# A change to a kernel

A Trainium2 kernel in raw Bass. Each change is traced through the code before it is run; then its result is given, and at the end why.

## The inputs

From the reference program:

~~~python
D_MODEL = 2048
BATCH = 1
SEQ = 256
DEPTH = 1
MIX_WIDTH = D_MODEL
POOL_WIDTH = MIX_WIDTH // 2
POOL_WINDOWS = (2, 4, 8, 16)
POOL_GROUP = POOL_WIDTH // len(POOL_WINDOWS)
FOX_WIDTH = MIX_WIDTH - POOL_WIDTH
FOX_HEADS = 8
FOX_HEAD_DIM = FOX_WIDTH // FOX_HEADS
Q_BLOCK = 128
IN_COLS = POOL_WIDTH + 3 * FOX_WIDTH + FOX_HEADS
N_MEM = 256
XATTN_HEADS = 4
XATTN_HEAD_DIM = D_MODEL // XATTN_HEADS
PEER_HEADS = 8
PEER_KEYS = 128
PEER_EXPERTS = PEER_KEYS * PEER_KEYS
PEER_QUERY_DIM = 256
PEER_HALF = PEER_QUERY_DIM // 2
PEER_TOPK = 16
PEER_TOKEN_CHUNK = 128
EPS = 1e-6
kernel_name = "hymba_pool_fox_peer_layer"
_drawn_inputs = setup_inputs
def setup_inputs(seed: int = 0) -> dict:
    key = jax.random.key(seed)
    ks = jax.random.split(key, 24)
    n = jax.random.normal
    D = D_MODEL
    f32 = jnp.float32
    return {
        "x": n(ks[0], (BATCH, SEQ, D), f32),
        "mem": n(ks[1], (BATCH, N_MEM, D), f32),
        "mix_norm": 1.0 + 0.05 * n(ks[2], (DEPTH, D), f32),
        "w_in": n(ks[3], (DEPTH, D, IN_COLS), f32) * D ** -0.5,
        "b_forget": 3.0 + 0.1 * n(ks[4], (DEPTH, FOX_HEADS), f32),
        "pool_w": n(ks[5], (DEPTH, len(POOL_WINDOWS), POOL_GROUP, POOL_GROUP), f32) * POOL_GROUP ** -0.5,
        "pool_scale": 1.0 + 0.1 * n(ks[6], (DEPTH, POOL_WIDTH), f32),
        "w_out": n(ks[7], (DEPTH, MIX_WIDTH, D), f32) * MIX_WIDTH ** -0.5,
        "xattn_norm": 1.0 + 0.05 * n(ks[8], (DEPTH, D), f32),
        "mem_norm": 1.0 + 0.05 * n(ks[9], (DEPTH, D), f32),
        "xattn_wq": n(ks[10], (DEPTH, D, D), f32) * D ** -0.5,
        "xattn_wk": n(ks[11], (DEPTH, D, D), f32) * D ** -0.5,
        "xattn_wv": n(ks[12], (DEPTH, D, D), f32) * D ** -0.5,
        "xattn_wo": n(ks[13], (DEPTH, D, D), f32) * D ** -0.5,
        "peer_norm": 1.0 + 0.05 * n(ks[14], (DEPTH, D), f32),
        "peer_wq": n(ks[15], (DEPTH, D, PEER_HEADS * PEER_QUERY_DIM), f32) * D ** -0.5,
        "peer_sub_keys": n(ks[16], (DEPTH, PEER_HEADS, 2, PEER_KEYS, PEER_HALF), f32) * PEER_HALF ** -0.5,
        "peer_u": n(ks[17], (DEPTH, PEER_EXPERTS, D), f32) * D ** -0.5,
        "peer_v": n(ks[18], (DEPTH, PEER_EXPERTS, D), f32) * 0.3,
        "final_norm": 1.0 + 0.05 * n(ks[19], (D,), f32),
    }
def setup_inputs(seed=0):
    import zlib
    import numpy as np
    out = dict(_drawn_inputs(seed))
    spreads = {}
    factors = {'b_forget': 24.424, 'xattn_norm': 5.683, 'mem_norm': 4.429, 'peer_norm': 6.705}
    for name, (base, spread) in spreads.items():
        noise = np.random.default_rng([zlib.crc32(name.encode()), seed]).standard_normal(out[name].shape)
        drawn = base * np.exp(spread * noise) if base else spread * noise
        out[name] = __import__('jax').numpy.asarray(drawn.astype(out[name].dtype))
    for name, factor in factors.items():
        out[name] = (out[name] * factor).astype(out[name].dtype)
    return out
~~~

## The kernel

This version passes the check below. Parts that the changes do not touch are left out, as marked.

~~~python
import concourse.bass as bass
from concourse import mybir
from contextlib import ExitStack
class Steps:
    def __init__(self, engine, semaphore, passed=None):
        self.engine, self.semaphore, self.passed, self.n = engine, semaphore, passed, 0
    def __call__(self, instruction, apart=False):
        instruction.then_inc(self.semaphore, 1)
        self.n, self.steps = self.n + 1, self.steps + 1
        self.engine.wait_ge(self.semaphore, self.n)
        if apart:
            self.engine.sem_inc(self.passed, 1)
# ... lines 13 to 23 left out
):
    F32, F32R, BF16, U32 = mybir.dt.float32, mybir.dt.float32r, mybir.dt.bfloat16, mybir.dt.uint32
    ALU, ACT, AX = mybir.AluOpType, mybir.ActivationFunctionType, mybir.AxisListType
    P = 128
    S, D = x.shape[1], x.shape[2]
    TT = S // P
    KT = D // P
    PW = pool_scale.shape[1]
    FH = b_forget.shape[1]
    FD = (D - PW) // FH
# ... lines 34 to 36 left out
    XT = D // XH // P
    XSCALE, FSCALE = float(D // XH) ** -0.5, float(FD) ** -0.5
    PH = peer_sub_keys.shape[1]
    KEYS = peer_sub_keys.shape[3]
    TOP = 16
    EPS = 1e-6
    LOW, MASKED = -3.0e38, -1.0e30
    assert TT == 2 and FD == P and XT == 4 and KEYS == P and S == mem.shape[1]
    CW, KC = 512, 2
# ... lines 46 to 48 left out
    CT = CW // P
# ... lines 50 to 52 left out
    for name, cols in (("in", PW + 3 * (D - PW)), ("k", D), ("v", D), ("out", D), ("q", D), ("o", D), ("peer", D)):
        ITEMS[name] = (at, cols // CW)
        at += cols // CW
    LAST = at - 1
    T_IN = (PW + 2 * (D - PW)) // CW
# ... lines 58 to 61 left out
    KB = 1024
    at_h, at_t1, at_t2 = base, base + 16 * KB, base + 48 * KB
    at_k, at_v, at_f = base + 80 * KB, base + 96 * KB, base + 120 * KB
    at_raw, at_split, at_small = base + 140 * KB, base + 156 * KB, base + 188 * KB
    small = [at_small]
    def put(name, shape, dt, offset=None):
        size = 4 if dt != BF16 else 2
        for n in shape[1:]:
            size *= n
        if offset is None:
            offset, small[0] = small[0], small[0] + (size + 31) // 32 * 32
        return nc.alloc_sbuf_tensor_at(name, shape, dt, offset=offset)
    h = put("h", [P, TT, D], F32, at_h)
    t1_hi, t1_lo = put("t1_hi", [P, KT, S], F32R, at_t1), put("t1_lo", [P, KT, S], F32R, at_t1 + 16 * KB)
    t2_hi, t2_lo = put("t2_hi", [P, KT, S], F32R, at_t2), put("t2_lo", [P, KT, S], F32R, at_t2 + 16 * KB)
    raw = put("raw", [P, RING, KC, CW], F32, at_raw)
    SLOTS = 3 * RING
    praw = put("praw", [P, SLOTS, KC, CW], F32, at_raw)
    t2f = put("t2f", [P, KT, S], F32, at_t2)
    w_hi = put("w_hi", [P, RING, KC, CW], F32R, at_split)
    w_lo = put("w_lo", [P, RING, KC, CW], F32R, at_split + 16 * KB)
    poolw = put("poolw", [P, len(WINDOWS), GT, GT * P], F32, at_t2)
    inv = put("inv", [P, len(WINDOWS), S], F32, at_t2 + 8 * KB)
    diff = put("diff", [P, len(WINDOWS) * GT, S], F32, at_t2 + 12 * KB)
    sel = put("sel", [FH, FH, P], F32, at_t2 + 20 * KB)
    sel_r = put("sel_r", [FH, FH, P], F32R, at_t2 + 24 * KB)
    cum = put("cum", [FH, S], F32, at_t2 + 28 * KB)
    cum_hi = put("cum_hi", [FH, S], F32R, at_t2 + 29 * KB)
    cum_lo = put("cum_lo", [FH, S], F32R, at_t2 + 30 * KB)
    wf = put("wf", [P, KT, FH], F32, at_t2 + 31 * KB)
    wf_hi = put("wf_hi", [P, KT, P], F32R, at_f)
    wf_lo = put("wf_lo", [P, KT, P], F32R, at_f + 8 * KB)
    normed = put("normed", [P, TT, D], F32, at_k)
    memk = put("memk", [P, KT, S], F32, at_k)
    hn = put("hn", [P, TT, D], F32, at_k)
    foxT = put("foxT", [P, PW // P + 2 * FH, S], F32, at_v)
    memv = put("memv", [P, TT, D], F32, at_v)
    peer_gain = put("peer_gain", [P, D], F32, at_v)
    scores = put("scores", [P, TT, PH * 2 * KEYS], F32, at_v)
    skT = put("skT", [P, PH * 2, KEYS], F32, at_v + 16 * KB)
    foxv = put("foxv", [P, TT, FH * P], F32, at_f)
    foxs = put("foxs", [P, FH, 3 * P], F32, at_f + 8 * KB)
    pad = 16
    winA = put("winA", [P, GT, pad + S], F32, at_f + 8 * KB)
    winB = put("winB", [P, GT, pad + S], F32, at_f + 8 * KB + 2304)
    fz, fa, fe, fones = (put(n, [FH, S], F32, at_f + (16 + k) * KB) for k, n in enumerate(("fz", "fa", "fe", "fones")))
    hs = put("hs", [P, 2, TT, CW], F32, at_f)
    qs = put("qs", [P, 2, XT, S], F32, at_f)
    xp = put("xp", [P, XH, TT, S], F32, at_f + 8 * KB)
    xpT = put("xpT", [P, 2, TT, S], F32, at_f)
# ... lines 112 to 118 stand in the diff
    BATCHES = P // WB
    HS = TOP * PH
    v_parts = (put("v_low", [P, 2, D], F32, at_t2 + 16 * KB), put("v_high", [P, 2, D], F32, at_split + 16 * KB),
               put("v_more", [P, 2, D], F32, at_k), put("v_last", [P, 1, D], F32, at_f))
    u_parts = (u_ring, put("u_mid", [P, 2, D], F32, at_t2), put("u_high", [P, 1, D], F32, at_f))
    VS = 4
# ... lines 125 to 132 stand in the diff
    y_out = put("y_out", [P, TT, D], F32, at_t2 + 16 * KB)
    ident = put("ident", [P, P], F32)
    mask = put("mask", [P, 2 * P], F32)
    zeros = put("zeros", [P, CW], BF16)
    junk = put("junk", [P, 2, CW], BF16)
    NG = 4 * KT + PW // P
    gain_rows = put("gain_rows", [NG, P], F32)
    gains = put("gains", [P, NG], F32)
    G_MIX, G_MEM, G_X, G_PEER, G_POOL = 0, KT, 2 * KT, 3 * KT, 4 * KT
    bf = put("bf", [FH, 1], F32)
    warm = put("warm", [P, 1], F32)
    sq = put("sq", [P, TT, 4], F32)
    ss = put("ss", [P, TT], F32)
    rt = put("rt", [P, TT], F32)
    rstd = put("rstd", [P, TT], F32)
# ... lines 148 to 153 left out
    lists = put("lists", [P, 3, TT, HS], F32, small[0] - 3 * KB)
# ... lines 155 to 158 left out
    cur = put("cur", [P, 2, KEYS], F32, at_f + 8 * KB)
    rest = put("rest", [P, 2, KEYS], F32, at_f + 9 * KB)
    top = put("top", [P, 2, TOP], F32)
    top_at = put("top_at", [P, 2, TOP], U32)
    cand = put("cand", [P, TOP, TOP], F32, at_f + 10 * KB)
    cand_rest = put("cand_rest", [P, TOP, TOP], F32, at_f + 11 * KB)
# ... lines 165 to 167 left out
    hot = put("hot", [P, 2, TOP, TOP], F32, at_f + 12 * KB)
# ... lines 169 to 180 left out
    diag = put("diag", [P, 4, P], F32, at_f + 14 * KB)
# ... lines 182 to 185 left out
    with ExitStack() as ctx:
        acc = ctx.enter_context(nc.psum_tensor("acc", [P, 2, 2, CW], F32))
        misc = ctx.enter_context(nc.psum_tensor("misc", [P, 4, CW], F32))
# ... lines 189 to 191 left out
        sk_landed, pgain_landed, fgain_landed, out_landed = sem("sk_landed"), sem("pgain_landed"), sem("fgain_landed"), sem("out_landed")
# ... lines 193 to 213 left out
        late_landed = [sem(f"late_landed{s}") for s in range(V2S)]
# ... lines 215 to 217 left out
        dot_done, gelu_done, wts_ready, diag_ready, v_used = sem("dot_done"), sem("gelu_done"), sem("wts_ready"), sem("diag_ready"), sem("v_used")
        y_gained, y_rstd = sem("y_gained"), sem("y_rstd")
        y_done, y_added, y_squared, y_var, y_root, y_ready = sem("y_done"), sem("y_added"), sem("y_squared"), sem("y_var"), sem("y_root"), sem("y_ready")
        dve_step, act_step, pool_step, passed = sem("dve_step"), sem("act_step"), sem("pool_step"), sem("passed")
        x_squared, table_ready, zero_ready, v_added, y_scaled = sem("x_squared"), sem("table_ready"), sem("zero_ready"), sem("v_added"), sem("y_scaled")
# ... lines 223 to 226 left out
        HW = CW // 2
        WKC = KC * CW // HW
        FIRST = ITEMS["peer"][0]
        def head_chunk(slot, kt, col, width):
            at = kt * HW + col
            return slot[:, at // CW, at % CW:at % CW + width]
# ... lines 233 to 238 left out
        TILE0 = PH * TOP
        def v_slot(i):
            return v_parts[i // 2][:, i % 2, :]
# ... lines 242 to 250 left out
        def last_dot(slot):
            return max(n for n in range(GROUPS * TOP) if u_index(n) == slot)
        def scatters(p):
            if p < PH:
                return range(0)
            if p >= GROUPS - WHOLE:
                return range(BATCHES + 8 * (p - GROUPS + WHOLE), BATCHES + 8 * (p - GROUPS + WHOLE + 1))
            return range(min(3 * (p - PH), BATCHES), min(3 * (p - PH) + 3, BATCHES))
        def u_turn(n):
            if n < 2 * TOP:
# ... lines 261 to 268 stand in the diff
            if p < 2:
                return range(0)
            return range(8 * (p - 2), 8 * (p - 1)) if p < PH else range(48 + 10 * (p - PH), 58 + 10 * (p - PH))
        def score_batch(b):
            return (b * HW, HW) if b < 2 else ((b - 1) * CW, CW)
        @block.sync
        def _(sp):
            def item(n, w, i, first=False, chunks=range(CH)):
                for j in chunks:
                    if not (first and j < RING):
                        sp.wait_ge((lo_even, lo_odd)[j % 2], n * HALF + (j // 2 - 1))
                    sp.dma_start(raw[:, j % RING, :, :],
                                 w[:, j * KC:(j + 1) * KC, bass.ts(i, CW)]).then_inc(raw_landed[j % RING], 16)
            for t in range(TT):
                sp.dma_start(h[:, t, :], x[0, t * P:(t + 1) * P, :]).then_inc(x_landed[t], 16)
            n0, _ = ITEMS["in"]
            item(n0, w_in_r, 0, first=True, chunks=range(1))
            for v, r in ((mix_norm, G_MIX), (mem_norm, G_MEM), (xattn_norm, G_X), (peer_norm, G_PEER), (pool_scale, G_POOL)):
                v2 = v.rearrange("o (k p) -> (o k) p", p=P)
                sp.dma_start(gain_rows[r:r + v2.shape[0], :], v2).then_inc(small_landed, 16)
            item(n0, w_in_r, 0, first=True, chunks=range(1, CH))
            item(1, w_in_r, 1)
            sp.dma_start(wf[:, :, :], w_in_r[:, :, PW + 3 * FH * P:]).then_inc(gate_landed, 16)
            sp.dma_start(bf[:, :], b_forget.rearrange("o f -> f o")).then_inc(gate_landed, 16)
            item(2, w_in_r, 2)
            sp.dma_start(poolw[:, :, :, :], pool_w[0].rearrange("g (c p) d -> p g c d", p=P)).then_inc(pool_landed, 16)
            item(3, w_in_r, 3)
            sp.wait_ge(tr_ready, PAIRS)
            for t in range(TT):
                sp.dma_start(normed[:, t, :], mem[0, t * P:(t + 1) * P, :]).then_inc(mem_landed, 16)
            with sp.Fori(4, ITEMS["in"][1]) as i:
                item(i, w_in_r, i)
            for name, w in (("k", w_k_r), ("v", w_v_r), ("out", w_out_r), ("q", w_q_r)):
                n0, items = ITEMS[name]
                with sp.Fori(0, items) as i:
# ... lines 304 to 306 left out
            sp.wait_ge(xpT_done, XH)
            sp.dma_start(skraw[:, :, :], peer_sub_keys[0].rearrange("h c k d -> k (h c) d")).then_inc(sk_landed, 16)
            item(n0, w_o_r, 0, chunks=range(HALF, CH))
            sp.wait_ge(xo_done, 2 * XH)
            sp.dma_start(peer_gain[:, :], peer_norm[0:1, :].to_broadcast([P, D])).then_inc(pgain_landed, 16)
            with sp.Fori(1, items) as i:
                item(i + n0, w_o_r, i)
            n0, items = ITEMS["peer"]
            for c in range(PC):
                i, j, u = c // CH, c % CH, c % SLOTS
                if c < RING:
                    sp.wait_ge((lo_even, lo_odd)[u % 2], n0 * HALF + (u // 2 - 1))
                elif c < SLOTS:
                    sp.wait_ge(chunk_used, n0 * CH - HALF + (u % RING + 1))
                else:
                    sp.wait_ge(peer_used, c - SLOTS + 1)
                if i == 0:
                    kt = j % HALF * WKC
                    sp.dma_start(praw[:, u, :, :].rearrange("p k (a c) -> p (k a) c", c=HW),
                                 w_peer_r[:, kt:kt + WKC, j // HALF * HW:(j // HALF + 1) * HW]).then_inc(peer_landed[u], 16)
                else:
                    sp.dma_start(praw[:, u, :, :], w_peer_r[:, j * KC:(j + 1) * KC, i * CW:(i + 1) * CW]).then_inc(peer_landed[u], 16)
            for t in range(DENSE):
                if t < 3:
                    sp.wait_ge(dot_done, last_dot(t) + 1)
                else:
                    sp.wait_ge(tile_used, t - 2)
                sp.dma_start(u_ring[:, t % 3, :], v_rows[(FROM + t) * KEYS:(FROM + t + 1) * KEYS, :]).then_inc(tile_landed[t % 3], 16)
                if t == 8:
                    sp.wait_ge(dot_done, GROUPS * TOP)
                    sp.dma_start(final_gain[:, :], final_norm.rearrange("(o d) -> o d", o=1).to_broadcast([P, D])).then_inc(fgain_landed, 16)
            for c in range(TT):
                for half in range(2):
                    sp.wait_ge((y_scaled, y_ready)[half], c + 1)
                    cols = slice(half * D // 2, (half + 1) * D // 2)
                    sp.dma_start(out[0, c * P:(c + 1) * P, cols], y_out[:, c, cols]).then_inc(out_landed, 16)
            sp.wait_ge(out_landed, 16 * 2 * TT)
        @block.gpsimd
        def _(pool):
            step = Steps(pool, pool_step)
            step(nc.gpsimd.memset(ident[:, :], 0.0))
            nc.gpsimd.affine_select(out=ident[:, :], in_=ident[:, :], compare_op=ALU.not_equal, fill=1.0,
                                    base=0, pattern=[[-1, P]], channel_multiplier=1).then_inc(consts, 1)
            def low_parts(n, half, chunks=None):
                for j in chunks or range(half * HALF, half * HALF + HALF, 2):
                    pool.wait_ge(hi_done, n * CH + (j + 1))
                    nc.gpsimd.tensor_tensor(w_lo[:, j % RING, :, :], raw[:, j % RING, :, :],
                                            w_hi[:, j % RING, :, :].bitcast(F32), ALU.subtract).then_inc(lo_even, 1)
# ... lines 355 to 388 left out
            def gather_v(n, slot, landed):
                last = FROM * KEYS - 1 if n // TOP < GROUPS - WHOLE else KEYS * KEYS - 1
                nc.gpsimd.indirect_dma_start(
                    out=v_slot(slot), out_offset=None, in_=v_rows,
# ... lines 393 to 398 left out
            for p in range(1, GROUPS):
                pool.wait_ge(routed, p + 1)
                share = v_share(p)
                for k in range(TOP):
                    gather_u(p, k)
                    for n in share[k * len(share) // TOP:(k + 1) * len(share) // TOP]:
                        if n >= VS:
                            pool.wait_ge(v_used, n - VS + 1)
                        elif n == 2:
                            pool.wait_ge(peer_used, PC - CH)
# ... lines 409 to 415 stand in the diff
                    pool.wait_ge(v_used, TILE0 - VS + m + 1)
                else:
                    pool.wait_ge(dot_done, GROUPS * TOP)
                gather_v(TILE0 + m, m % V2S, late_landed[m % V2S])
        @block.scalar
        def _(act):
            def high_parts(n, half, first=False, chunks=None):
                for j in chunks or range(half * HALF, half * HALF + HALF):
                    act.wait_ge(raw_landed[j % RING], n * (2 * 16) + 16 * (j // RING + 1))
                    if not first:
                        act.wait_ge(chunk_used, n * CH + (j - RING + 1))
                    nc.scalar.activation(w_hi[:, j % RING, :, :], raw[:, j % RING, :, :], ACT.Copy).then_inc(hi_done, 1)
# ... lines 428 to 435 left out
            def pair_hi(pair, bank, hi, kt, gain):
                act.wait_ge(tr_ready, pair + 1)
                for kk in range(2):
                    ins = nc.scalar.activation(hi[:, bass.ds(kt + kk, 1), :], misc[:, bank, kk * S:(kk + 1) * S], ACT.Copy,
                                               scale=gains[:, bass.ds(kt + (gain + kk), 1)])
# ... lines 441 to 446 left out
            nc.scalar.activation(normed[:, 1, D // 2:], h[:, 1, D // 2:], ACT.Square, accum_out=sq[:, 1, 1:2]).then_inc(x_squared, 1)
# ... lines 448 to 450 left out
            nc.scalar.activation(normed[:, 1, 0:D // 2], h[:, 1, 0:D // 2], ACT.Copy, scale=rstd[:, 1:2]).then_inc(normed_ready[1], 1)
            high_parts(0, 0, first=True, chunks=range(1))
            act.wait_ge(gains_ready, 1)
            for p in range(PAIRS):
                pair_hi(PAIR0["x"] + p, p % 4, t1_hi, 2 * p, G_MIX)
                if p == 0:
                    nc.scalar.activation(normed[:, 1, D // 2:], h[:, 1, D // 2:], ACT.Copy, scale=rstd[:, 1:2]).then_inc(normed_ready[1], 1)
# ... lines 458 to 468 left out
            nc.scalar.activation(wf_hi[:, :, 0:FH], wf[:, :, :], ACT.Copy).then_inc(wf_hi_done, 1)
# ... lines 470 to 473 left out
            nc.scalar.activation(fe[:, :], fa[:, :], ACT.Exp, scale=-1.0).then_inc(act_step, 1)
# ... lines 475 to 477 left out
            for i in range(4):
                square_sums(lambda t: normed[:, t, i * CW:(i + 1) * CW], i, i, fresh=i == 0)
# ... lines 480 to 483 left out
            nc.scalar.activation(normed[:, 1, :], normed[:, 1, :], ACT.Copy, scale=rstd[:, 1:2]).then_inc(normed_ready[1], 1)
            high_parts(T_IN + 1, 1)
            high_parts(T_IN + 2, 0)
            for g in range(len(WINDOWS)):
                act.wait_ge(poolT_done, g + 1)
                for dt in range(GT):
                    col = G_POOL + g * GT + dt
                    ins = nc.scalar.activation(t1_hi[:, g * GT + dt, :], misc[:, g, dt * S:(dt + 1) * S], ACT.Copy,
                                               scale=gains[:, col:col + 1])
                ins.then_inc(tr_hi, 1)
            for p in range(PAIRS):
                act.wait_ge(tr_ready, PAIR0["mem"] + p + 1)
                for kk in range(2):
                    ins = nc.scalar.activation(t2_hi[:, 2 * p + kk, :], misc[:, p % 4, kk * S:(kk + 1) * S], ACT.Copy,
                                               scale=gains[:, G_MEM + 2 * p + kk:G_MEM + 2 * p + kk + 1])
# ... lines 499 to 503 left out
            for f in range(FH):
                if f == FH // 2:
                    high_parts(n0 + 1, 1)
                for t in range(TT):
                    part = foxs[:, f, t * P:(2 * t + 1) * P]
                    nc.scalar.activation(part, part, ACT.Exp, bias=fneg[:, f, t:t + 1], scale=FSCALE,
# ... lines 510 to 513 left out
            def fox_hi(f):
                act.wait_ge(fo_done, f + 1)
                nc.scalar.activation(t1_hi[:, PW // P + f, :], misc[:, 2 + f % 2, 0:S], ACT.Copy).then_inc(fo_hi, 1)
# ... lines 517 to 528 left out
            def residual_items(name, hi, gain, pair0, squares0):
                n0, items = ITEMS[name]
                for i in range(items):
# ... lines 532 to 537 left out
                    nc.scalar.activation(h[:, :, i * CW:(i + 1) * CW], hs[:, i % 2, :, :], ACT.Copy).then_inc(h_copied, 1)
                    square_sums(lambda t: hs[:, i % 2, t, :], i, i + squares0)
            def x_exps(i):
                q = i % 2
                for t in range(TT):
                    act.wait_ge(xneg_ready, i * TT + t + 1)
                    nc.scalar.activation(xp[:, i, t, :], misc[:, 2 * q + t, 0:S], ACT.Exp, bias=xneg[:, q, t:t + 1],
                                         scale=xfac[:, t:t + 1], accum_out=xsum[:, q, t:t + 1]).then_inc(xexp_done, 1)
# ... lines 546 to 556 left out
            for u in range(2 * XH):
                act.wait_ge(xo_done, u + 1)
                nc.scalar.activation(t1_hi[:, 2 * u:2 * u + 2, :], xo_bank(u).rearrange("p (a s) -> p a s", a=2),
                                     ACT.Copy).then_inc(xo_hi, 1)
# ... lines 561 to 563 left out
            root(4)
            def gate_exp(g):
                act.wait_ge(nbest_ready, g + 1)
                nc.scalar.activation(exps[:, :], best[:, :], ACT.Exp, bias=neg_best[:, 0:1],
                                     accum_out=exp_sum[:, 0:1]).then_inc(gexp_done, 1)
            def diagonals(ns):
                for n in ns:
                    act.wait_ge(wts_ready, n // TOP + 1)
                    if n >= 4:
                        act.wait_ge(v_used, n - 3)
# ... lines 574 to 580 stand in the diff
            def weights_T(b):
                c, t = b // BATCHES, b % BATCHES * WB
                act.wait_ge(wT_done, b + 1)
                nc.scalar.activation(wT[c][:, :, t:t + WB], acc[:, 0, b % 2, 0:WB * DENSE].rearrange("p (t x) -> p x t", x=DENSE),
                                     ACT.Copy).then_inc(wT_copied, 1)
            def gelu(g, q, c):
                act.wait_ge(dots_summed, g + 1)
                nc.scalar.activation(acts[:, q, :], dot_sums[:, q, :], ACT.Gelu, scale=rstd[:, c:c + 1]).then_inc(gelu_done, 1)
            def period(p):
# ... lines 590 to 595 left out
                        weights_T(b)
                gelu(p, p % 2, p // PH)
            def finish(c):
                for i in range(4):
                    act.wait_ge(y_added, 4 * c + i + 1)
                    if c or i >= 2:
                        act.wait_ge(y_squared, 4 * c + i - 1)
                    nc.scalar.activation(junk[:, i % 2, :], y_sum[:, c, i * CW:(i + 1) * CW], ACT.Square,
                                         accum_out=sq[:, c, i:i + 1]).then_inc(y_squared, 1)
                act.wait_ge(y_var, c + 1)
                nc.scalar.activation(rt[:, c:c + 1], ss[:, c:c + 1], ACT.Sqrt).then_inc(y_root, 1)
                act.wait_ge(y_rstd, c + 1)
                nc.scalar.activation(y_out[:, c, 0:D // 2], y_out[:, c, 0:D // 2], ACT.Copy, scale=rstd[:, c:c + 1]).then_inc(y_scaled, 1)
            def evacuate_queries(i):
                act.wait_ge(peer_used, i * CH + CH)
                if i >= 2:
                    act.wait_ge(ps_done, TT * i)
                if i == 0:
                    nc.scalar.activation(pq[:, 0, CT // 2:, :], acc[:, 1, 0, :].rearrange("p (c s) -> p c s", s=S), ACT.Copy).then_inc(acc_free, 1)
                    return
                nc.scalar.activation(pq[:, i % 2, :, :], acc[:, (i + 1) % 2, :, :].rearrange("p b (c s) -> p (b c) s", s=S),
                                     ACT.Copy).then_inc(acc_free, 1)
            def peer_scores(b):
                at, width = score_batch(b)
                act.wait_ge(rstd_ready, 4)
                for t in range(TT):
                    act.wait_ge(ps_done, b * TT + t + 1)
                    ins = nc.scalar.activation(scores[:, t, at:at + width], misc[:, 2 * (b % 2) + t, 0:width], ACT.Copy, scale=rstd[:, t:t + 1])
                ins.then_inc(scores_ready, 1)
            act.wait_ge(peer_used, HALF)
            nc.scalar.activation(pq[:, 0, 0:2, P:S], acc[:, 0, 1, 0:2 * P].rearrange("p (c s) -> p c s", s=P), ACT.Copy).then_inc(head_read, 1)
# ... lines 627 to 629 left out
            nc.scalar.activation(scores[:, 1, at:at + width], misc[:, 1, 0:width], ACT.Copy, scale=rstd[:, 1:2]).then_inc(second_scores, 1)
# ... lines 631 to 636 left out
            evacuate_queries(2)
            peer_scores(3)
            gelu(0, 0, 0)
            evacuate_queries(items - 1)
            peer_scores(items)
            gate_exp(2)
            gelu(1, 1, 0)
            gate_exp(3)
            for p in range(2, GROUPS):
# ... lines 646 to 655 stand in the diff
            step = Steps(dve, dve_step, passed=passed)
            def low_parts(n, half, chunks=None):
                for j in chunks or range(half * HALF + 1, half * HALF + HALF, 2):
                    dve.wait_ge(hi_done, n * CH + (j + 1))
                    nc.vector.tensor_tensor(w_lo[:, j % RING, :, :], raw[:, j % RING, :, :],
                                            w_hi[:, j % RING, :, :].bitcast(F32), ALU.subtract).then_inc(lo_odd, 1)
            def reciprocal_root(k, sums):
                if sums is not None:
                    dve.wait_ge(squares, sums)
                    step(nc.vector.tensor_reduce(ss[:, :], sq[:, :, :], AX.X, ALU.add))
                nc.vector.tensor_scalar(ss[:, :], ss[:, :], 1.0 / D, EPS, ALU.mult, ALU.add).then_inc(var_ready, 1)
                dve.wait_ge(root_ready, k)
                nc.vector.reciprocal(rstd[:, :], rt[:, :]).then_inc(rstd_ready, 1)
                dve.wait_ge(rstd_ready, k)
            def pair_lo(done, count, bank, hi, lo, kt, gain):
                dve.wait_ge(done, count)
                for kk in range(2):
                    ins = nc.vector.scalar_tensor_tensor(
                        lo[:, bass.ds(kt + kk, 1), :], misc[:, bank:bank + 1, kk * S:(kk + 1) * S],
                        gains[:, bass.ds(kt + (gain + kk), 1)], hi[:, bass.ds(kt + kk, 1), :].bitcast(F32),
                        ALU.mult, ALU.subtract)
# ... lines 677 to 691 left out
            step(nc.vector.tensor_tensor_reduce(out=normed[:, 1, 0:D // 2], in0=h[:, 1, 0:D // 2], in1=h[:, 1, 0:D // 2], scale=1.0, scalar=0.0,
                                                op0=ALU.mult, op1=ALU.add, accum_out=sq[:, 1, 0:1]))
# ... lines 694 to 696 left out
            for half in range(2):
                cols = slice(half * D // 2, (half + 1) * D // 2)
                nc.vector.tensor_scalar(normed[:, 0, cols], h[:, 0, cols], rstd[:, 0:1], None, ALU.mult).then_inc(normed_ready[0], 1)
# ... lines 700 to 729 left out
            nc.vector.scalar_tensor_tensor(fa[:, :], fz[:, :], -1.0, fz[:, :], ALU.mult, ALU.max).then_inc(fa_ready, 1)
            dve.wait_ge(fa_ready, 1)
            step(nc.vector.tensor_scalar(fz[:, :], fz[:, :], 0.0, None, ALU.min))
            def window_diff(g):
# ... lines 734 to 741 left out
                step(nc.vector.tensor_tensor(b[:, :, pad:], a[:, :, pad:], row, ALU.mult))
# ... lines 743 to 753 left out
            nc.vector.tensor_scalar(normed[:, 0, :], normed[:, 0, :], rstd[:, 0:1], None, ALU.mult).then_inc(normed_ready[0], 1)
            low_parts(T_IN + 1, 0, chunks=(1,))
            evacuate(T_IN, 0, foxv[:, :, 0:CW])
# ... lines 757 to 760 left out
            step(nc.vector.tensor_tensor_scan(fa[:, :], fones[:, :], fz[:, :], 0.0, ALU.mult, ALU.add))
            step(nc.vector.tensor_scalar(cum[:, :], fa[:, :], -1.0 / FSCALE, None, ALU.mult))
# ... lines 763 to 769 left out
            evacuate(T_IN + 1, 1, foxv[:, :, CW:2 * CW])
            low_parts(T_IN + 2, 0, chunks=(3,))
            dve.wait_ge(consts, 6)
            for f in range(FH):
                for t in range(TT):
                    u = f * TT + t
                    dve.wait_ge(qk_done, u + 1)
                    nc.vector.tensor_tensor_reduce(
                        out=foxs[:, f, t * P:(2 * t + 1) * P], in0=misc[:, u % 4, 0:(t + 1) * P], in1=mask[:, (1 - t) * P:2 * P],
                        scale=1.0, scalar=LOW, op0=ALU.add, op1=ALU.max, accum_out=fmax[:, f, t:t + 1]).then_inc(qk_read, 1)
            dve.wait_ge(qk_read, FH * TT)
            nc.vector.tensor_scalar(fneg[:, :, :], fmax[:, :, :], -FSCALE, None, ALU.mult).then_inc(fneg_ready, 1)
            for g in range(len(WINDOWS)):
                dve.wait_ge(tr_hi, PAIRS + g + 1)
                for dt in range(GT):
                    col = G_POOL + g * GT + dt
                    ins = nc.vector.scalar_tensor_tensor(
                        t1_lo[:, g * GT + dt, :], misc[:, g, dt * S:(dt + 1) * S], gains[:, col:col + 1],
                        t1_hi[:, g * GT + dt, :].bitcast(F32), ALU.mult, ALU.subtract)
# ... lines 789 to 802 left out
            for f in range(FH):
                for t in range(TT):
                    part = foxs[:, f, t * P:(2 * t + 1) * P]
                    ins = nc.vector.tensor_scalar(part, part, frec[:, f, t:t + 1], None, ALU.mult)
# ... lines 807 to 830 left out
            with dve.Fori(0, items // 2) as b:
                for q in range(2):
# ... lines 833 to 835 left out
                    evacuate(i + n0, q, memv[:, :, bass.ds(i * CW, CW)])
# ... lines 837 to 840 left out
            def residual_items(name, hi, lo, gain, pair0):
                n0, items = ITEMS[name]
                for i in range(items):
# ... lines 844 to 853 left out
                    nc.vector.tensor_tensor(hs[:, i % 2, :, :], acc[:, i % 2, :, :], h[:, :, i * CW:(i + 1) * CW],
# ... lines 855 to 857 left out
                    if name == "o":
                        dve.wait_ge(pgain_landed, 16)
                        dve.wait_ge(acc_free, n0 + i + 3)
                        step(nc.vector.tensor_tensor(hn[:, :, i * CW:(i + 1) * CW], hs[:, i % 2, :, :],
                                                     peer_gain[:, i * CW:(i + 1) * CW].unsqueeze(1).to_broadcast([P, TT, CW]), ALU.mult))
            def x_max(i):
                q = i % 2
                for t in range(TT):
                    dve.wait_ge(xs_done, i * TT + t + 1)
                    step(nc.vector.tensor_reduce(xmax[:, q, t:t + 1], misc[:, 2 * q + t, 0:S], AX.X, ALU.max))
                    nc.vector.tensor_scalar(xneg[:, q, t:t + 1], xmax[:, q, t:t + 1], xfac[:, t:t + 1], -1.0,
                                            ALU.mult, ALU.mult).then_inc(xneg_ready, 1)
            def x_norm(i):
                q = i % 2
                for t in range(TT):
                    dve.wait_ge(xexp_done, i * TT + t + 1)
                    step(nc.vector.reciprocal(xrec[:, q, t:t + 1], xsum[:, q, t:t + 1]))
                    nc.vector.tensor_scalar(xp[:, i, t, :], xp[:, i, t, :], xrec[:, q, t:t + 1], None,
                                            ALU.mult).then_inc(xp_ready, 1)
            residual_items("out", t2_hi, t2_lo, G_X, PAIR0["h1"])
            n0, items = ITEMS["q"]
            for i in range(items):
# ... lines 880 to 883 left out
                else:
                    turn_lo(PAIR0["h1"], ITEMS["out"][1] - 1, t2_hi, t2_lo, G_X)
                    reciprocal_root(3, 2 * 4 * TT)
                    step(nc.vector.tensor_scalar(xfac[:, :], rstd[:, :], XSCALE, None, ALU.mult))
# ... lines 888 to 914 left out
            nc.vector.tensor_scalar(scores[:, 0, at:at + width], misc[:, 0, 0:width], rstd[:, 0:1], None, ALU.mult).then_inc(first_scores, 1)
# ... lines 916 to 936 left out
            def route_experts(g):
                c = g // PH
                nc.vector.tensor_scalar(neg_best[:, :], best[:, 0:1], -1.0, None, ALU.mult).then_inc(nbest_ready, 1)
# ... lines 940 to 944 left out
                step(nc.vector.tensor_tensor(hot[:, :, :, :], hot[:, :, :, :],
                                             top_at[:, :, :].unsqueeze(2).to_broadcast([P, 2, TOP, TOP]), ALU.mult))
                at = slice(g % PH * TOP, (g % PH + 1) * TOP)
                step(nc.vector.tensor_reduce(lists[:, 0:2, c, at], hot[:, :, :, :], AX.X, ALU.add))
                nc.vector.scalar_tensor_tensor(idx[:, g, :], lists[:, 0, c, at], float(KEYS), lists[:, 1, c, at],
                                               ALU.mult, ALU.add).then_inc(routed, 1)
            def gates(g):
                dve.wait_ge(gexp_done, g + 1)
                step(nc.vector.reciprocal(exp_rec[:, :], exp_sum[:, :]))
                step(nc.vector.tensor_scalar(gate[:, g % 4, :], exps[:, :], exp_rec[:, 0:1], None, ALU.mult))
# ... lines 955 to 957 left out
            def weights(g):
                c, at = g // PH, slice(g % PH * TOP, (g % PH + 1) * TOP)
                dve.wait_ge(gelu_done, g + 1)
                step(nc.vector.tensor_tensor(lists[:, 2, c, at], acts[:, g % 2, :], gate[:, g % 4, :], ALU.mult))
                nc.vector.scalar_tensor_tensor(low_wts[:, g, :], lists[:, 0, c, at], float(FROM if g < GROUPS - WHOLE else KEYS), lists[:, 2, c, at],
                                               ALU.is_lt, ALU.mult).then_inc(wts_ready, 1)
            def take_lists(c):
                dve.wait_ge(lists_done, c + 1)
                rows = HS if c == 0 else HS - WHOLE * TOP
                step(nc.vector.tensor_copy(listsT[0:rows, :, :].rearrange("p a t -> p (a t)"), acc[0:rows, 1, 0, 0:3 * P]))
            def one_hots(b):
                t, q, rows = b % BATCHES * WB, b % 2, HS if b < BATCHES else HS - WHOLE * TOP
                if b >= 2:
                    dve.wait_ge(wT_done, b - 1)
                nc.vector.tensor_tensor(hotA[0:rows, q, :, :], listsT[0:rows, 1, t:t + WB].unsqueeze(2).to_broadcast([rows, WB, KEYS]),
                                        keys[0:rows, :].unsqueeze(1).to_broadcast([rows, WB, KEYS]), ALU.is_equal)
                step(nc.vector.tensor_tensor(hotB[0:rows, q, :, :], listsT[0:rows, 0, t:t + WB].unsqueeze(2).to_broadcast([rows, WB, DENSE]),
                                             keys[0:rows, FROM:].unsqueeze(1).to_broadcast([rows, WB, DENSE]), ALU.is_equal))
                nc.vector.tensor_tensor(hotB[0:rows, q, :, :], hotB[0:rows, q, :, :],
                                        listsT[0:rows, 2, t:t + WB].unsqueeze(2).to_broadcast([rows, WB, DENSE]),
                                        ALU.mult).then_inc(hot_ready, 1)
            def dot_products(g, q, c, ks, first=False):
                for k in ks:
# ... lines 981 to 984 left out
                    nc.vector.tensor_tensor_reduce(out=product[:, 0:D // 2], in0=u_slot(n)[:, 0:D // 2], in1=hn[:, c, 0:D // 2], scale=1.0, scalar=0.0,
                                                   op0=ALU.mult, op1=ALU.add, accum_out=dots[:, q, 0, k:k + 1])
                    nc.vector.tensor_tensor_reduce(out=product[:, D // 2:], in0=u_slot(n)[:, D // 2:], in1=hn[:, c, D // 2:], scale=1.0, scalar=0.0,
                                                   op0=ALU.mult, op1=ALU.add, accum_out=dots[:, q, 1, k:k + 1]).then_inc(dot_done, 1)
# ... lines 989 to 1010 left out
            def add_values(m):
                dve.wait_ge(late_landed[m % V2S], 16 * (m // V2S + 1))
                if m:
                    dve.wait_ge(v_added, added_before(m))
                nc.vector.scalar_tensor_tensor(y_sum[:, 1, :], v_slot(m % V2S), low_wts[:, PH + m // TOP, m % TOP:m % TOP + 1],
                                               (y_sum if m else h)[:, 1, :], ALU.mult, ALU.add).then_inc(v_added, 1)
            def finish(c):
                dve.wait_ge(y_done, c + 1)
                for i in range(4):
                    cols = slice(i * CW, (i + 1) * CW)
                    if c == 0:
                        ins = nc.vector.tensor_tensor(y_sum[:, c, cols], misc[:, i, :], h[:, c, cols], ALU.add)
                    else:
                        ins = nc.vector.tensor_tensor(y_sum[:, c, cols], acc[:, i // 2, i % 2, :], y_sum[:, c, cols], ALU.add)
                    ins.then_inc(y_added, 1)
                dve.wait_ge(fgain_landed, 16)
                dve.wait_ge(y_added, 4 * c + 4)
                step(nc.vector.tensor_tensor(y_out[:, c, 0:D // 2], y_sum[:, c, 0:D // 2], final_gain[:, 0:D // 2], ALU.mult))
                dve.wait_ge(y_squared, 4 * (c + 1))
                step(nc.vector.tensor_reduce(ss[:, c:c + 1], sq[:, c, :], AX.X, ALU.add))
                nc.vector.tensor_scalar(ss[:, c:c + 1], ss[:, c:c + 1], 1.0 / D, EPS, ALU.mult, ALU.add).then_inc(y_var, 1)
                dve.wait_ge(y_root, c + 1)
                nc.vector.reciprocal(rstd[:, c:c + 1], rt[:, c:c + 1]).then_inc(y_rstd, 1)
                dve.wait_ge(y_rstd, c + 1)
                nc.vector.scalar_tensor_tensor(y_out[:, c, D // 2:D], y_sum[:, c, D // 2:D], rstd[:, c:c + 1], final_gain[:, D // 2:D],
                                               ALU.mult, ALU.mult).then_inc(y_ready, 1)
            def route(g):
                route_keys(g)
                route_pairs(g)
                route_experts(g)
            route(0)
            dot_products(0, 0, 0, range(0, 4), first=True)
            gates(0)
            dot_products(0, 0, 0, range(4, 8))
            dve.wait_ge(scores_ready, 1)
            route(1)
            dot_products(0, 0, 0, range(8, TOP))
            sum_dots(0, 0)
            gates(1)
            dot_products(1, 1, 0, range(0, 8))
            weights(0)
            dot_products(1, 1, 0, range(8, AHEAD))
            dve.wait_ge(scores_ready, 2)
            route(2)
            gates(2)
            dot_products(1, 1, 0, range(AHEAD, TOP))
            sum_dots(1, 1)
            route(3)
            gates(3)
            for g in range(2, GROUPS):
# ... lines 1061 to 1070 stand in the diff
            def chunk_ready(n, j):
                pe.wait_ge((lo_even, lo_odd)[j % 2], n * HALF + (j // 2 + 1))
            def products(n, q, hi, lo, turned, between={}, ready=None):
                pe.wait_ge(acc_free, n + 1)
                for j in range(CH):
                    if ready is not None:
                        pe.wait_ge(ready[0], ready[1] + j + 1)
                    chunk_ready(n, j)
                    s = j % RING
                    for kk in range(KC):
# ... lines 1081 to 1273 left out
            def head_chunks(bank, half, j, cols):
                u, width = half * HALF + j, cols.stop - cols.start
                for kk in range(WKC):
                    kt = j * WKC + kk
                    for ct in range(2):
                        ins = nc.tensor.matmul(bank[:, ct * width:(ct + 1) * width], head_chunk(praw[:, u], kk, ct * P, P),
                                               t2f[:, kt, cols], start=kt == 0 and ct == 0,
# ... lines 1281 to 1322 left out
            query_item(2, HALF - 1)
            query_item(3, HALF - 1)
            p_scores(4)
            pe.wait_ge(scores_ready, items)
            low = [misc[:, n, :] for n in range(4)]
            high = [acc[:, n // 2, n % 2, :] for n in range(4)]
            def take_values(n):
                pe.wait_ge(v_landed[n % VS], 16 * (n // VS + 1))
                pe.wait_ge(diag_ready, n + 1)
                for i, o in enumerate(low):
# ... lines 1333 to 1344 stand in the diff
                    pe.wait_ge(wT_copied, BATCHES)
                rows = HS if c == 0 else HS - WHOLE * TOP
                for a in range(3):
                    ins = nc.tensor.transpose(acc[0:rows, 1, 0, a * P:(a + 1) * P], lists[:, a, c, 0:rows], ident[:, :])
                ins.then_inc(lists_done, 1)
            def scatter_weights(b):
                rows = HS if b < BATCHES else HS - WHOLE * TOP
                pe.wait_ge(hot_ready, b + 1)
                if b >= 2:
                    pe.wait_ge(wT_copied, b - 1)
                for t in range(WB):
                    ins = nc.tensor.matmul(acc[:, 0, b % 2, t * DENSE:(t + 1) * DENSE], hotA[0:rows, b % 2, t, :], hotB[0:rows, b % 2, t, :],
                                           start=True, stop=True)
# ... lines 1358 to 1364 stand in the diff
            for p in range(2, GROUPS):
                share, turns = v_share(p), scatters(p)
                if p == PH:
                    turn_lists(0)
                if p == GROUPS - WHOLE:
                    turn_lists(1)
                for i in range(10):
                    for n in share[i:i + 1]:
                        take_values(n)
                    for b in turns[i * len(turns) // 10:(i + 1) * len(turns) // 10]:
                        scatter_weights(b)
            pe.wait_ge(wT_copied, 2 * BATCHES)
            for t in range(DENSE):
                pe.wait_ge(tile_landed[t % 3], 16 * (t // 3 + 1))
# ... lines 1379 to 1390 stand in the diff
def kernel(**inputs):
    import numpy as _np
    import concourse.bacc as _bacc
    from concourse import mybir as _mybir
    from concourse.bass_utils import run_bass_kernel_spmd as _run
    nc = _bacc.Bacc("TRN2", target_bir_lowering=False, num_devices=1)
    arrays, args = {}, []
    for name in _INS:
        a = _np.ascontiguousarray(inputs[name])
# ... lines 1400 to 1407 left out
~~~

## The check

Each version is built for the chip and then run in the instruction-level simulator with its race detector on. The run must end, and the outputs must be finite and agree with the reference within bounds. A version can fail by a data race, a semaphore race, a deadlock, NaN or inf, wrong values, a read of memory that it has not written, or a refusal by the build. The simulator fills memory that was never written with NaN and refuses most reads of bytes that still belong to an earlier tile. The race detector takes semaphore waits and drains, with what follows from them, as order. Queue order serves between TensorE's matmuls and transposes, except in the row-tile case below; on another engine it does not order a compute instruction's write after an earlier compute instruction's read, whatever the distance. It also counts as data races, when nothing orders them, two engines on one PSUM bank and 32-partition quadrant, reads included; two matmuls from different row tiles of one tiling mode into one bank and quadrant; and two Pool instructions in which different Q7 cores both read or both write the same 16 partitions, the cores being counted from each operand's start partition. A wait on an engine's compute instruction covers its earlier compute instructions. Most reads of SBUF or PSUM bytes last written under another tensor's name are refused, padding included.

## Change 1, to the kernel above

~~~diff
--- before.py
+++ after.py
@@ -112,7 +112,7 @@
     skraw = put("skraw", [P, PH * 2, P], F32, at_f + 8 * KB)
     pq = put("pq", [P, 2, CT, S], F32, at_f)
     u_ring = put("u_ring", [P, 4, D], F32, at_t1)
-    DENSE = 40
+    DENSE = 48
     WHOLE = 2
     FROM = KEYS - DENSE
     WB = 8
@@ -125,8 +125,8 @@
     V2S = 7
     wT = (put("wT0", [P, DENSE, P], F32, at_raw), put("wT1", [P, DENSE, P], F32, at_v))
     final_gain = put("final_gain", [P, D], F32, at_t1 + 24 * KB)
-    hotB = put("hotB", [P, 2, WB, DENSE], F32, at_raw + 20 * KB)
-    listsT = put("listsT", [P, 3, P], F32, at_raw + 22 * KB + 512)
+    hotB = put("hotB", [P, 2, WB, DENSE], F32)
+    listsT = put("listsT", [P, 3, P], F32)
     hotA = put("hotA", [P, 2, WB, P], F32, at_raw + 24 * KB)
     product = put("product", [P, D], BF16, at_f + 16 * KB)
     y_sum = put("y_sum", [P, TT, D], F32, at_t2)
@@ -261,8 +261,11 @@
                 return n // 4 + 1
             turn = (n - 2 * TOP) // 7 + 1
             return turn if (n - 2 * TOP) % 7 >= 4 else turn + 2 * TOP // 4
+        LATE = TILE0 - TOP
         def by_pe(m):
-            return m % 16 == 11
+            return m >= LATE and m % 2 == 1
+        def late_turn(m):
+            return TILE0 + (m - LATE) // 2
         def added_before(m):
             return sum(not by_pe(i) for i in range(m))
         def v_share(p):
@@ -409,7 +412,7 @@
                         gather_v(n, n % VS, v_landed[n % VS])
             for m in range(TILE0):
                 if m >= V2S and by_pe(m - V2S):
-                    pool.wait_ge(v_used, TILE0 + (m - V2S) // 16 + 1)
+                    pool.wait_ge(v_used, late_turn(m - V2S) + 1)
                 elif m >= V2S:
                     pool.wait_ge(v_added, added_before(m - V2S + 1))
                 elif m < VS:
@@ -574,7 +577,7 @@
                     nc.scalar.activation(diag[:, n % 4, :], ident[:, :], ACT.Copy,
                                          scale=low_wts[:, n // TOP, n % TOP:n % TOP + 1]).then_inc(diag_ready, 1)
             def late_diagonal(m):
-                n = TILE0 + m // 16
+                n = late_turn(m)
                 act.wait_ge(v_used, n - 3)
                 nc.scalar.activation(diag[:, n % 4, :], ident[:, :], ACT.Copy,
                                      scale=low_wts[:, PH + m // TOP, m % TOP:m % TOP + 1]).then_inc(diag_ready, 1)
@@ -646,10 +649,10 @@
                 period(p)
             nc.scalar.activation(warm[:, :], zeros[:, 0:1], ACT.Sqrt).then_inc(table_ready, 1)
             act.wait_ge(wts_ready, GROUPS)
-            for m in range(TILE0):
-                if by_pe(m):
-                    late_diagonal(m)
-            finish(0)
+            for m in range(LATE + 1, TILE0, 2):
+                if m == LATE + 5:
+                    finish(0)
+                late_diagonal(m)
             finish(1)
         @block.vector
         def _(dve):
@@ -1061,10 +1064,11 @@
                 period(g)
             weights(GROUPS - 1)
             for m in range(TILE0):
+                if m == LATE:
+                    finish(0)
                 if not by_pe(m):
                     add_values(m)
             dve.wait_ge(v_added, added_before(TILE0))
-            finish(0)
             finish(1)
         @block.tensor
         def _(pe):
@@ -1333,12 +1337,12 @@
                     ins = nc.tensor.matmul(o, diag[:, n % 4, :], v_slot(n % VS)[:, i * CW:(i + 1) * CW], start=False, stop=False)
                 ins.then_inc(v_used, 1)
             def take_late(m):
-                n = TILE0 + m // 16
+                n = late_turn(m)
                 pe.wait_ge(late_landed[m % V2S], 16 * (m // V2S + 1))
                 pe.wait_ge(diag_ready, n + 1)
                 for i, o in enumerate(high):
-                    ins = nc.tensor.matmul(o, diag[:, n % 4, :], v_slot(m % V2S)[:, i * CW:(i + 1) * CW], start=False, stop=False)
-                ins.then_inc(v_used, 1)
+                    ins = nc.tensor.matmul(o, diag[:, n % 4, :], v_slot(m % V2S)[:, i * CW:(i + 1) * CW], start=False, stop=m == TILE0 - 1)
+                return ins
             def turn_lists(c):
                 pe.wait_ge(wts_ready, PH if c == 0 else GROUPS - WHOLE)
                 if c:
@@ -1358,7 +1362,7 @@
                 ins.then_inc(wT_done, 1)
             def dense_tile(t, c):
                 for i, o in enumerate((low, high)[c]):
-                    ins = nc.tensor.matmul(o, wT[c][:, t, :], u_ring[:, t % 3, i * CW:(i + 1) * CW], start=c == 1 and t == 0, stop=t == DENSE - 1)
+                    ins = nc.tensor.matmul(o, wT[c][:, t, :], u_ring[:, t % 3, i * CW:(i + 1) * CW], start=c == 1 and t == 0, stop=c == 0 and t == DENSE - 1)
                 return ins
             for o in low:
                 nc.tensor.matmul(o, zeros[:, 0:P], zeros[:, :], start=True, stop=False)
@@ -1379,12 +1383,12 @@
                 ins = dense_tile(t, 0)
                 if t < DENSE - 3:
                     dense_tile(t, 1).then_inc(tile_used, 1)
-                if t % 5 == 3:
-                    take_late(16 * (t // 5) + 11)
             ins.then_inc(y_done, 1)
             for t in range(DENSE - 3, DENSE):
-                ins = dense_tile(t, 1)
-            ins.then_inc(y_done, 1)
+                dense_tile(t, 1)
+            for m in range(LATE + 1, TILE0 - 1, 2):
+                take_late(m).then_inc(v_used, 1)
+            take_late(TILE0 - 1).then_inc(y_done, 1)
 _INS = ['x', 'mem', 'mix_norm', 'w_in', 'b_forget', 'pool_w', 'pool_scale', 'w_out', 'xattn_norm', 'mem_norm', 'xattn_wq',
         'xattn_wk', 'xattn_wv', 'xattn_wo', 'peer_norm', 'peer_wq', 'peer_sub_keys', 'peer_u', 'peer_v', 'final_norm']
 _OUTS = [((1, 256, 2048), 'float32')]
~~~

### Trace

1. The hunks, in order.
 - `DENSE` goes from 40 to 48, so `FROM` goes from 88 to 80. This touches `wT`, `hotB`, the scatter banks and the dense loops.
 - `hotB` and `listsT` move from `at_raw + 20 KB` to the small area.
 - `by_pe` now picks odd m from `LATE` = 128 − 16 = 112 upward; `late_turn` is new.
 - The gather wait on `v_used` uses `late_turn`.
 - `late_diagonal` uses `late_turn` for its slot in `diag`.
 - The ACT tail runs m = 113, 115, …, 127, with `finish(0)` placed before 117.
 - The DVE tail runs `finish(0)` at m = 112, before that add.
 - `take_late` returns its instruction and sets stop at m = 127.
 - `dense_tile` no longer sets stop for c = 1.
 - PE takes the late rows after all dense tiles; the last one increments `y_done`.

2. Space for `wT`. Each `wT` is 48 × 128 × 4 = 24576 bytes, 24 KB. `wT0` covers at_raw to at_raw + 24 KB, where `hotA` begins. `hotA` is 2 × 8 × 128 × 4 = 8 KB and ends at at_raw + 32 KB, which is `at_split + 16 KB`, the start of `v_high`. `wT1` covers at_v to at_v + 24 KB = at_f. The new last 4 KB of `wT1` lies on the tail of `skT`, whose scores are finished by `pe.wait_ge(scores_ready, items)`, long before batches 16 and up. No new neighbour is hit.

3. The small area. `hotB` takes 2 × 8 × 48 × 4 = 3072 bytes and `listsT` 1536 bytes, both multiples of 32. Every later small name moves by 4608 bytes, and `lists` at `small[0] - 3 * KB` moves with them, so its overlay is the same. Part of the small list is left out, so the total cannot be formed. Both new homes are written before being read: `one_hots` writes `hotB` and `take_lists` writes `listsT`.

4. Scatter banks. `acc[:, 0, b % 2, t * DENSE:(t + 1) * DENSE]` ends at 8 × 48 = 384 columns, below the 512 of one PSUM bank. `weights_T` reads the same 384 and views them as (8, 48). The shapes agree.

5. Can the late counters deadlock? `late_turn(113)` = 128, `late_turn(115)` = 129, `late_turn(127)` = 135. `late_diagonal(113)` waits `v_used` ≥ 125, which the 128 early takes supply. `late_diagonal(121)` has n = 132 and waits for 129, supplied by `take_late(113)`. `late_diagonal(127)` waits for 132, supplied by the take of 119. Gather 120 has m − 7 = 113, by PE, and waits for 129; gather 126 has m − 7 = 119 and waits for 132. Gather 127 has m − 7 = 120, on DVE, and waits `added_before(121)` = 112 + 5 = 117, the count after adding 112, 114, 116, 118, 120. The takes increment `v_used` seven times, up to 135, which is enough for every wait above.

6. Does `finish(0)` in mid-tail close a cycle? DVE waits `y_done` ≥ 1, which PE raises after the c = 0 dense tiles and before any `take_late`. The c = 0 tiles need `wT_copied` and `tile_landed`, not the late rows. ACT reaches `finish(0)` after two diagonals that only need `v_used` 125 and 126. `fgain_landed` comes from the sync queue after `dot_done` reaches its end. No cycle appears in the printed lines.

7. Accumulation in `high`. The c = 1 group starts with `start=c == 1 and t == 0`, adds through t = 47, then receives eight diagonal products, with stop on m = 127. These matmuls share an engine, and the Trainium skill's PSUM page says matmuls start and complete in program order, so PSUM writes land in issue order. DVE reads `acc` in `finish(1)` only after `y_done` reaches 2, raised by the last take. `finish(0)` reads `misc`, banks that the late takes do not touch. This holds.

8. What does `finish(0)` write, and who else holds those bytes at m = 112? It writes `y_out[:, c, 0:D // 2]` and later `y_out[:, c, D // 2:D]` with c = 0. `y_out` is placed at `at_t2 + 16 * KB`, so `y_out[:, 0, :]` is the first 8 KB from there. `v_parts` begins with `put("v_low", [P, 2, D], F32, at_t2 + 16 * KB)`, and `v_slot(i)` returns `v_parts[i // 2][:, i % 2, :]`. So `v_slot(0)` is exactly the bytes of `y_out[:, 0, :]`, and `v_slot(1)` those of `y_out[:, 1, :]`.

9. Which late rows use slot 0 after that point? With V2S = 7, m % 7 = 0 at m = 105, 112, 119 and 126. Row 105 is added by DVE before m = 112. Row 112 is even, hence not `by_pe`, so DVE adds it in `add_values(112)`, directly after `finish(0)`.

10. When may gather 112 write? It waits on m − 7 = 105: `v_added` ≥ `added_before(106)` = 106. That is met once DVE has added row 105, so the gather may be issued while DVE adds rows 106 to 111. Its DMA into slot 0 then runs beside `finish(0)`.

11. Does any wait order that DMA before the `y_out` write? Before writing, DVE waits `y_done` ≥ 1, `fgain_landed`, `y_added` ≥ 4, and the earlier `late_landed` counts. For m = 105 the count was 16 × 16 = 256 on `late_landed[0]`. Row 112 is seen only at 16 × 17 = 272, waited for in `add_values(112)`, which comes after `finish(0)`. `y_done` comes from PE, which has waited for no late row by then. Nor does the gather wait for `finish(0)`: its only threshold is 106. So DMA and DVE write the same 8 KB with no order between them.

12. What follows on slot 0? If row 112 lands first, `finish(0)` overwrites it, and `add_values(112)` reads bytes last written as `y_out`, which is refused or gives wrong sums. Row 119 is gathered after `v_added` ≥ 113 with no wait on `out_landed` or `y_scaled`. It can therefore overwrite `y_out[:, 0, :]` while ACT scales it and the sync queue sends it out.

13. Slot 1 and `finish(1)`. Rows 113, 120 and 127 use slot 1. `finish(1)` waits for `v_added`, then for `y_done` ≥ 2, which follows the take of row 127, so those bytes are free. In the version before, `finish(0)` also stood behind all adds and late takes; the move removed exactly that protection for slot 0.

14. Weighing. Counters, banks, accumulation and the raw region close; the small total stays open. The certain fault is `y_out[:, 0, :]` over `v_slot(0)` while row 112 and later rows use it. The unordered DVE write against the gather's DMA write is met at `finish(0)`, before the stale read in `add_values(112)`, on any schedule. A data race is the forecast, with the refused read of another tensor's bytes as the second possibility.

Verdict before the run: it fails with a data race (chance of passing: 3 in 100).

### Result

The version read memory that it had not written, or went out of bounds.

~~~text
RuntimeError: Attempt to read data for sbuf tensor v_low_93 (id: 50) accessed memory that's potentially conflicting with
  - y_out_107 (line 73, 
~~~

## Trying a fix

Steps 8 to 12 found it: the cut message refuses a read of `v_low_93` (id 50) over `y_out_107`, the row-112 read after `finish(0)`. A repair needs a home for `y_out` that no late slot shares; the 16 KB of `h` are spent by each write.

~~~diff
--- before.py
+++ after.py
@@ -131,5 +131,5 @@
     product = put("product", [P, D], BF16, at_f + 16 * KB)
     y_sum = put("y_sum", [P, TT, D], F32, at_t2)
-    y_out = put("y_out", [P, TT, D], F32, at_t2 + 16 * KB)
+    y_out = put("y_out", [P, TT, D], F32, at_h)
     ident = put("ident", [P, P], F32)
     mask = put("mask", [P, 2 * P], F32)
~~~

`add_values(0)` is the last printed read of `h[:, 1, :]`, and the four adds of `finish(0)` are the last of `h[:, 0, :]`; `y_added` ≥ 4 precedes the first `y_out` write. `y_out` fills exactly the 16 KB up to `at_t1`, so the space total stays, and slots 0 and 1 lose their second owner. The risk is a left-out reader of `h`, or a race that the refused read hid. Both look small. Chance of passing: 88 in 100.

The patched version passed the check.

The pass confirms that `y_out` may lie on `h` once `h` is spent. The left-out lines, any of which might read `h` late, were a risk that the run bears out as harmless; a chip run was not made. "the row-112 read" is an inference: the message names no row and no instruction. "A repair needs a home" is too strong: a `finish(0)` whose output writes wait for the last add and the last take from slot 0 would part the two as well, without the early output. The patch cures the fault, adds no wait, and keeps the early `finish(0)` and the late rows on PE.

## Why change 1 failed

The check's own rule decides the case: most reads of SBUF bytes last written under another tensor's name are refused, and this one was. Before the change, `dve.wait_ge(v_added, added_before(TILE0))` stood before `finish(0)`, and every late take came before the first `y_done`, so no slot was still in use when the output was written.

By the code, a chip could be harmed too: where gather 112 lands before `finish(0)` writes, row 112 is replaced by output data before it is added (not run).

The trace in hindsight. Step 14 went wrong. It says the unordered write "is met at `finish(0)`, before the stale read in `add_values(112)`, on any schedule", and so ranks the race first. That assumes the check stops at the second write; nothing printed says when a race is reported. Nor is the pair met at `finish(0)` on any schedule: where gather 112 lands after `finish(0)` has written, the gather's write is the second one. Step 12 had already followed the other branch: "If row 112 lands first, `finish(0)` overwrites it, and `add_values(112)` reads bytes last written as `y_out`". The early threshold in step 10 makes that branch the likely one. The race of step 11 is real as an ordering gap, but the message does not show it.

The recounted numbers of steps 5 and 9 to 11 hold. Step 12's second fault, gather 119 over `y_out[:, 0, :]` while it is scaled and sent out, is absent from the patched version, whose `y_out` shares no bytes with the slots.

To carry over. When an output stage is moved ahead of remaining gathers, compare its buffer's address with every slot still to be filled or read. If a gather may land before the overwriting write and its reader, on whichever engine, comes after that write, expect in most cases the refused read under the other name; where no wait or drain, nor what follows from them, orders the two writes, there is a race as well.
